# A change to a kernel

A Trainium2 kernel in raw Bass. Each change is traced through the code before it is run; then its result is given, and at the end why.

## The inputs

From the reference program:

~~~python
D_MODEL = 1024
BATCH = 1
SEQ = 256
DEPTH = 2
N_MIXERS = 2
N_GLA_LAYERS = (DEPTH + 1) // 2
N_SB_LAYERS = DEPTH // 2
D_FF = 2816
EPS = 1e-6
GLA_HEADS = 4
GLA_DK = D_MODEL // 2
GLA_DV = D_MODEL
GLA_HK = GLA_DK // GLA_HEADS
GLA_HV = GLA_DV // GLA_HEADS
GLA_GATE_RANK = 16
GLA_GATE_TAU = 16.0
GLA_CHUNK = 64
GLA_IN_COLS = GLA_DK + GLA_DK + GLA_DV + GLA_DV + GLA_GATE_RANK
SB_HEADS = 16
SB_HD = D_MODEL // SB_HEADS
SB_QBLOCK = 128
SB_IN_COLS = 3 * D_MODEL
DEPTH_2 = 1
D_MIX = D_MODEL
D_CONV = D_MIX // 2
D_ATTN = D_MIX - D_CONV
CONV_WIDTH = 3
CONV_GROUPS = 8
HEAD_DIM = 64
V_DIM = 2 * HEAD_DIM
N_HEADS = D_ATTN // V_DIM
Q_WIDTH = N_HEADS * 2 * HEAD_DIM
D_IN = 3 * D_CONV + 2 * Q_WIDTH + N_HEADS * V_DIM
Q_BLOCK = 128
N_EXPERT_GROUPS = 4
EXPERTS_PER_GROUP = 8
TOP_K = 2
D_EXPERT = D_MODEL // 2
_drawn_inputs = setup_inputs
def setup_inputs(seed=0):
    out = dict(first_inputs(seed))
    for name, value in second_inputs(seed + 1).items():
        if name != "x":
            out[name + "_2"] = value
    return out
def setup_inputs(seed=0):
    import zlib
    import numpy as np
    out = dict(_drawn_inputs(seed))
    spreads = {}
    factors = {'conv_out_g_2': 12.511,
     'q_norm_g_2': 4.094,
     'k_norm_g_2': 4.936,
     'lambda_k2_2': 3.907,
     'attn_subln_g_2': 13.408,
     'lambda_q1_2': 2.948,
     'ffn_norm_g_2': 5.352}
    for name, (base, spread) in spreads.items():
        noise = np.random.default_rng([zlib.crc32(name.encode()), seed]).standard_normal(out[name].shape)
        drawn = base * np.exp(spread * noise) if base else spread * noise
        out[name] = __import__('jax').numpy.asarray(drawn.astype(out[name].dtype))
    for name, factor in factors.items():
        out[name] = (out[name] * factor).astype(out[name].dtype)
    return out
~~~

## The kernel

This version passes the check below. Parts that the changes do not touch are left out, as marked.

~~~python
from contextlib import ExitStack
import numpy as np
import concourse.bass as bass
from concourse import mybir
F32 = mybir.dt.float32
F32R = mybir.dt.float32r
I32 = mybir.dt.int32
U32 = mybir.dt.uint32
ALU = mybir.AluOpType
ACT = mybir.ActivationFunctionType
AX = mybir.AxisListType.X
P = 128
TOKENS = 256
TT = TOKENS // P
D = 1024
KD = D // P
EPS = 1e-6
BANK = 512
SLOT = 2048
RING = 3
D_FF = 2816
CHUNK = 256
N_CHUNKS = D_FF // CHUNK
FFN_PIECES = 3 * N_CHUNKS
IN_CHUNKS = 6
IN_PIECES = 2 * IN_CHUNKS
OUT_PIECES = 4
HALF_D = 512
GLA_HEADS, GLA_K, GLA_V, GLA_RANK = 4, 128, 256, 16
GLA_TAU = 16.0
GLA_COLS = IN_CHUNKS * BANK + GLA_RANK
LEVELS = [64, 32, 16, 8, 4, 2, 1]
SB_HEADS, SB_HD = 16, 64
GROUP = 4
SB_GROUPS = SB_HEADS // GROUP
DA_HEADS, DA_HD, DA_V = 4, 64, 128
# ... lines 37 to 40 left out
GROUPS, PER_GROUP, EXPERTS = 4, 8, 32
# ... lines 42 to 47 left out
FIRST_PIECE = {}
_at = 0
for _name, _n in [("ffn0", FFN_PIECES), ("gla_in", IN_PIECES), ("gla_out", OUT_PIECES), ("ffn1", FFN_PIECES),
                  ("ffn2", FFN_PIECES), ("sb_in", IN_PIECES), ("sb_out", OUT_PIECES), ("ffn3", FFN_PIECES),
# ... lines 52 to 58 stand in the diff
        def sb(name, shape, dt=F32):
            return ctx.enter_context(nc.sbuf_tensor(name, shape, dt))
        def sem(name):
            return ctx.enter_context(nc.semaphore(name))
        raw = sb("raw", [P, RING, SLOT])
        high = sb("high", [P, RING, SLOT], F32R)
        low = sb("low", [P, RING, SLOT], F32R)
        hT_high = sb("hT_high", [P, KD, TOKENS], F32R)
        hT_low = sb("hT_low", [P, KD, TOKENS], F32R)
# ... lines 68 to 74 left out
        gain = sb("gain", [P, 2, D])
        square = sb("square", [P, D])
        proj = sb("proj", [P, TT, GLA_COLS])
        stat = sb("stat", [P, 64])
        eps = sb("eps", [P, 1])
        ident = sb("ident", [P, P])
# ... lines 81 to 89 left out
        gkw_high = sb("gkw_high", [P, KD, GLA_RANK], F32R)
        gkw_low = sb("gkw_low", [P, KD, GLA_RANK], F32R)
# ... lines 92 to 103 left out
        psum = ctx.enter_context(nc.psum_tensor("psum", [P, 8, BANK], F32))
        def banks(a, n=1):
            return psum[:, a:a + n, :].rearrange("p b n -> p (b n)")
        Y = [banks(0, 2), banks(2, 2)]
        GU = [banks(4), banks(5)]
        TURN_A = banks(6)
        TURN_X = banks(7)
        conv_rows = nc.dram_tensor("conv_rows", (TOKENS + CONV_W - 1, D_CONV), F32, kind="Internal").ap()
        landed = [sem(f"landed{i}") for i in range(2 * RING)]
# ... lines 113 to 122 stand in the diff
        a_turned, a_high, a_low = sem("a_turned"), sem("a_high"), sem("a_low")
        in_first, in_copied = sem("in_first"), [sem("in_copied0"), sem("in_copied1")]
        g = {n: sem("gla_" + n) for n in ("rank", "rank_sb", "rankT", "rankT_sb", "z", "abs", "ln", "qkT", "q_sb",
                                          "k_sb", "diff", "decay", "scaled", "scores", "kept", "out", "sq", "silu", "summed", "roots")}
        s = {n: sem("sb_" + n) for n in ("qkT", "q_sb", "k_sb", "z", "z_sb", "ln", "sp", "sums", "arg", "exp", "w",
# ... lines 128 to 137 left out
        w_in = {"gla_in": t["gla_w_in"][0], "sb_in": t["sb_w_in"][0], "mix_in": t["w_in_2"][0]}
        w_out = {"gla_out": t["gla_w_out"][0], "sb_out": t["sb_w_out"][0], "mix_out": t["w_out_2"][0]}
        ffns = [(t[f"ffn{1 + i % 2}_w_gate"][i // 2], t[f"ffn{1 + i % 2}_w_up"][i // 2],
                 t[f"ffn{1 + i % 2}_w_down"][i // 2]) for i in range(4)]
        gains = [t["ffn1_norm"][0], t["mix_norm"][0], t["ffn2_norm"][0], t["ffn1_norm"][1], t["mix_norm"][1],
                 t["ffn2_norm"][1], t["final_norm"], t["attn_norm_g_2"][0], t["ffn_norm_g_2"][0]]
        TURN_OF_NORM = {0: 0, 1: 1, 2: 3, 3: 4, 4: 5, 5: 7, 7: 8, 8: 10}
        GLA_TURN, SB_TURN, MIX_TURN = 2, 6, 9
        H_ORDER = ["n0", "n1", "gla", "n2", "n3", "n4", "sb", "n5", "n7", "mix", "n8"]
# ... lines 147 to 159 left out
        def piece_loads(sp, p, r, parts):
            slots = RING if p < MOE + RING else 2 * RING
            if p >= RING or not isinstance(r, int):
                sp.wait_ge(split, p - slots + 1 + scales_with(r, 3))
            if p == MOE + RING:
                sp.wait_ge(h_ready, 2 * H_ORDER.index("mix") + TT)
            for dst, src in parts:
                sp.dma_start(dst, src).then_inc(landed_of(p, r)[0], 16)
# ... lines 168 to 176 left out
        def product(pe, psum_out, lhs_high, lhs_low, rhs_high, rhs_low, start, stop=False):
            pe.matmul(psum_out, lhs_high, rhs_high, start=start, stop=False, skip_group_check=True)
            pe.matmul(psum_out, lhs_high, rhs_low, start=False, stop=False, skip_group_check=True)
            return pe.matmul(psum_out, lhs_low, rhs_high, start=False, stop=stop, skip_group_check=True)
        def gate_up_parts(p, w_gate, w_up, half, col):
            dst = raw_of(p).rearrange("p (k n) -> p k n", k=4)
            rows = slice(half * 4 * P, (half + 1) * 4 * P)
            return [(dst[:, :, i * CHUNK:(i + 1) * CHUNK],
                     w[rows, bass.ds(col, CHUNK)].rearrange("(k p) n -> p k n", p=P)) for i, w in enumerate((w_gate, w_up))]
# ... lines 186 to 189 left out
        def in_parts(p, w, half, n):
            dst = raw_of(p).rearrange("p (k n) -> p k n", k=4)
            src = w[half * 4 * P:(half + 1) * 4 * P, n * BANK:(n + 1) * BANK].rearrange("(k p) n -> p k n", p=P)
            return [(dst[:, 2 * i:2 * i + 2, :], src[:, 2 * i:2 * i + 2, :]) for i in range(2)]
        def four_k(buf, p):
            return buf[:, p % RING, :].rearrange("p (k n) -> p k n", k=4)
        def two_k(buf, p):
            return buf[:, p % RING, :].rearrange("p (k n) -> p k n", k=2)
        def ffn_loads(sp, i):
# ... lines 199 to 206 left out
            last = b + FFN_PIECES - 1
            piece_loads(sp, last, 0, down_parts(last, w_down, (N_CHUNKS - 1) * CHUNK))
        def in_loads(sp, name):
            for n in range(IN_CHUNKS):
                for half in range(2):
                    p = FIRST_PIECE[name] + 2 * n + half
                    piece_loads(sp, p, 0, in_parts(p, w_in[name], half, n))
        def out_loads(sp, name):
# ... lines 215 to 277 stand in the diff
                q = p + half
                pe.wait_ge(split, q + 1 + scales_with(r, 3))
                for tt in range(TT):
                    for k in range(4):
                        kk = 4 * half + k
                        tok = slice(tt * P, (tt + 1) * P)
                        ins = product(pe, GU[tt], hT_high[:, kk, tok], hT_low[:, kk, tok], four_k(high, q)[:, k, :],
                                      four_k(low, q)[:, k, :], start=kk == 0, stop=kk == KD - 1)
# ... lines 286 to 291 stand in the diff
                for k in range(2):
# ... lines 293 to 319 stand in the diff
                act.activation(gate[:, tt, :], GU[tt][:, 0:CHUNK], ACT.Silu).then_inc(gate_ready, 1)
        def gate_dve(dve, count):
            for tt in range(TT):
                dve.wait_ge(gate_ready, count + tt + 1 - 2)
                dve.tensor_tensor(act_tok[:, tt, :], gate[:, tt, :], GU[tt][:, CHUNK:2 * CHUNK],
                                  ALU.mult).then_inc(act_ready, 1)
        def flat(buf):
            return buf[:, :, :].rearrange("p k n -> p (k n)")
        def ffn_act(act, i):
            b, done = FIRST_PIECE[f"ffn{i}"], N_CHUNKS * i
# ... lines 330 to 339 left out
        def ffn_dve(dve, i):
            b, done = FIRST_PIECE[f"ffn{i}"], N_CHUNKS * i
            def chunk(p, r, number):
# ... lines 343 to 346 left out
                dve.tensor_tensor(flat(aT_low), TURN_A, flat(aT_high).bitcast(F32), ALU.subtract).then_inc(a_low, 1)
                split_piece(dve, p + 2, r)
            chunk(b + 2, 0, done + 1)
# ... lines 350 to 375 stand in the diff
                round_piece(act, b + 2 * n + 3)
# ... lines 377 to 406 stand in the diff
        def out_dve(dve, name):
# ... lines 408 to 419 left out
        grank = area.take(TT * GLA_RANK)
# ... lines 421 to 423 left out
        STEPS = [P] + LEVELS
# ... lines 425 to 439 stand in the diff
                ins = pe.transpose(TURN_X[0:GLA_RANK, tt * P:(tt + 1) * P], grank[:, tt * GLA_RANK:(tt + 1) * GLA_RANK],
                                   ident[:, :])
            ins.then_inc(g["rankT"], 1)
            for w, off in ((2, 0), (4, 512)):
                for hd in range(GLA_HEADS):
                    for tt in range(TT):
                        dst = banks(w, 2)[:, hd * TOKENS + tt * P:hd * TOKENS + (tt + 1) * P]
# ... lines 447 to 477 left out
            for hd in range(GLA_HEADS):
# ... lines 479 to 482 left out
                cols = slice(hd * GLA_V, (hd + 1) * GLA_V)
                pe.matmul(Y[0][:, cols], diag(0), v(0), start=hd % 2 == 0, stop=True, skip_group_check=True)
                pe.matmul(Y[1][:, cols], diag(1), v(1), start=hd % 2 == 0, stop=False, skip_group_check=True)
# ... lines 486 to 495 stand in the diff
                c = slice(hd * TOKENS, (hd + 1) * TOKENS)
# ... lines 497 to 500 left out
            act.activation(glog, gabs, ACT.Ln, bias=ones[:, 0:1]).then_inc(g["ln"], 1)
            act.activation(gq, banks(2, 2), ACT.Copy, scale=float(GLA_K) ** -0.5).then_inc(g["q_sb"], 1)
            for n, B in enumerate(STEPS):
# ... lines 504 to 509 left out
                act.activation(gek.rearrange("p (m n) -> p m n", **w), v[:, :, 0:B], ACT.Exp,
                               scale=-1.0 / GLA_TAU).then_inc(g["decay"], 1)
            act.wait_ge(g["out"], 1)
            for tt in range(TT):
                act.activation((square[:, :], gdiff)[tt], Y[tt], ACT.Square).then_inc(g["sq"], 1)
            for tt in range(TT):
                act.activation(gsilu[tt], proj[:, tt, 2048:3072], ACT.Silu).then_inc(g["silu"], 1)
# ... lines 517 to 523 stand in the diff
            split_piece(dve, FIRST_PIECE["gla_out"] + 2)
            dve.wait_ge(g["rankT"], 1)
            dve.tensor_copy(grankT[0:GLA_RANK, :], TURN_X[0:GLA_RANK, 0:TOKENS]).then_inc(g["rankT_sb"], 1)
# ... lines 527 to 568 left out
            for tt in range(TT):
                for hd in range(GLA_HEADS):
                    c, n = slice(hd * GLA_V, (hd + 1) * GLA_V), 24 + 4 * tt + hd
                    ins = dve.scalar_tensor_tensor(h[:, tt, c], Y[tt][:, c], stat[:, n:n + 1], gla_gain[:, :],
                                                   ALU.mult, ALU.mult)
# ... lines 574 to 580 stand in the diff
            src = banks(2 + 2 * (n % 2), 2)
# ... lines 582 to 602 left out
        def turn_columns(pe, dst, off, tiles, signal):
            for k in range(tiles):
                for tt in range(TT):
                    ins = pe.transpose(dst[:, k * TOKENS + tt * P:k * TOKENS + (tt + 1) * P],
# ... lines 607 to 613 stand in the diff
            pe.wait_ge(s["q_sb"], 1)
# ... lines 615 to 636 left out
            for gr in range(SB_GROUPS):
# ... lines 638 to 654 left out
                w, dst = sz[gr % 2], banks(6 + gr % 2)
                for i in range(GROUP):
# ... lines 657 to 660 left out
                    to = dst[:, TOKENS + i * SB_HD:TOKENS + (i + 1) * SB_HD]
                    pe.matmul(to, w[:, c * TOKENS + P:(c + 1) * TOKENS], v0, start=False, stop=False,
                              skip_group_check=True)
# ... lines 664 to 671 stand in the diff
            act.wait_ge(s["qkT"], 1)
            act.activation(sq_T, banks(0, 4), ACT.Copy, scale=float(SB_HD) ** -0.5).then_inc(s["q_sb"], 1)
            def softplus_tail(gr):
# ... lines 675 to 680 left out
                act.activation(v, v, ACT.Ln, bias=ones[:, 0:1]).then_inc(s["ln"], 1)
            softplus_tail(0)
            for gr in range(SB_GROUPS):
                if gr + 1 < SB_GROUPS:
# ... lines 685 to 691 stand in the diff
            split_piece(dve, FIRST_PIECE["sb_out"] + 2)
# ... lines 693 to 706 left out
                dve.tensor_tensor(late_part(v), late_part(v), mask, ALU.mult).then_inc(s["sp"], 1)
            copy_z(0)
            softplus(0)
            for gr in range(SB_GROUPS):
# ... lines 711 to 723 left out
                for tt in range(TT):
                    last = gr == SB_GROUPS - 1
                    ins = dve.tensor_copy(h[:, tt, gr * TOKENS:(gr + 1) * TOKENS], src[:, tt * TOKENS:(tt + 1) * TOKENS])
                    if last:
# ... lines 728 to 734 stand in the diff
        mdot = [area.take(2 * 3 * P) for _ in range(2)]
# ... lines 736 to 748 left out
# ... lines 749 to 755 stand in the diff
            pe.wait_ge(m["q_sb"], 1)
            pe.wait_ge(m["k_sb"], 1)
            def dots(hd):
                if hd >= 2:
                    pe.wait_ge(m["dots_sb"], hd - 1)
                for c in range(2):
                    rows, at, dst = slice(DA_HD * c, DA_HD * (c + 1)), hd * TOKENS, banks(2 * (hd % 2) + c)
# ... lines 763 to 768 left out
            for hd in range(DA_HEADS):
# ... lines 770 to 781 left out
# ... lines 782 to 789 stand in the diff
            wait_proj(act, "mix_in")
            act.activation(by_tile(msquare), both(QK, 2 * D_CONV), ACT.Square).then_inc(m["qk_sq"], 1)
            act.wait_ge(m["qk_sum"], 1)
            act.activation(stat[:, 0:32], stat[:, 32:64], ACT.Sqrt, scale=1.0 / DA_HD, bias=eps[:, :]).then_inc(m["qk_root"], 1)
# ... lines 794 to 806 left out
            for hd in range(DA_HEADS):
# ... lines 808 to 810 left out
                act.activation(maT[hd % 2], banks(4 + hd % 2)[:, 0:3 * P], ACT.Copy).then_inc(m["aT_sb"], 1)
# ... lines 812 to 814 left out
            act.activation(square[:, :], banks(6, 2), ACT.Square).then_inc(m["sq"], 1)
# ... lines 816 to 822 stand in the diff
            split_piece(dve, FIRST_PIECE["mix_out"] + 2)
            wait_proj(dve, "mix_in")
            dve.tensor_tensor(both(XC, D_CONV), both(XC, D_CONV), both(CG, D_CONV), ALU.mult).then_inc(m["u"], 1)
            dve.wait_ge(m["qk_sq"], 1)
            dve.tensor_reduce(stat[:, 32:64], msquare.rearrange("p (a n) -> p a n", n=DA_HD), AX, ALU.add).then_inc(m["qk_sum"], 1)
# ... lines 828 to 857 left out
                dve.tensor_scalar(stat[:, 4 + at:8 + at], stat[:, 32 + at:36 + at], -1.0, None, ALU.mult).then_inc(m["bias"], 1)
# ... lines 859 to 883 left out
            for tt in range(TT):
# ... lines 885 to 888 left out
                for hd in range(DA_HEADS):
                    c = slice(hd * DA_V, (hd + 1) * DA_V)
                    n = 16 + 4 * tt + hd
# ... lines 892 to 898 stand in the diff
# ... lines 899 to 941 left out
        count, rank = counts[:, 0:EXPERTS], counts[:, EXPERTS:]
# ... lines 943 to 952 left out
# ... lines 953 to 959 stand in the diff
        XT = hT_high[:, :, 0:P]
# ... lines 961 to 966 left out
        def route_dve(dve, step):
# ... lines 968 to 1053 left out
            dve.tensor_copy(plan_f[:, 1:1 + EXPERTS], iota[:, 0:EXPERTS])
# ... lines 1055 to 1064 stand in the diff
                                  router_high[:, k, :], router_low[:, k, :], start=tt == 0 and k == 0)
# ... lines 1066 to 1282 left out
        def moe_dve(dve, step):
# ... lines 1284 to 1339 left out
            for tt in range(TT):
                dve.tensor_tensor(x[:, tt, :], Y[tt], x[:, tt, :], ALU.add).then_inc(final, 1)
# ... lines 1342 to 1360 stand in the diff
            out_loads(sp, "sb_out")
# ... lines 1362 to 1372 stand in the diff
                sp.dma_start(out[0, tt * P:(tt + 1) * P, :], x[:, tt, :]).then_inc(stored_out, 16)
            sp.wait_ge(stored_out, TT * 16)
        @block.gpsimd
        def _(pool):
            n_steps = [0]
            def step(ins):
                n_steps[0] += 1
                ins.then_inc(pool_step, 1)
                pool.wait_ge(pool_step, n_steps[0])
# ... lines 1382 to 1415 left out
            for k in range(2, 9):
                if k - 2 != 6:
                    pool.wait_ge(h_ready, 2 * H_ORDER.index(f"n{k - 2}") + 2)
# ... lines 1419 to 1430 stand in the diff
            n_steps = [0]
            def step(ins):
                n_steps[0] += 1
                ins.then_inc(act_step, 1)
                act.wait_ge(act_step, n_steps[0])
# ... lines 1436 to 1472 stand in the diff
            n_steps = [0]
            def step(ins):
                n_steps[0] += 1
                ins.then_inc(dve_step, 1)
# ... lines 1477 to 1532 stand in the diff
        "sb_w_out", "final_norm", "attn_norm_g_2", "w_in_2", "conv_w_2", "conv_out_g_2", "q_norm_g_2", "k_norm_g_2",
# ... lines 1534 to 1549 left out
~~~

## The check

Each version is built for the chip and then run in the instruction-level simulator with its race detector on. The run must end, and the outputs must be finite and agree with the reference within bounds. A version can fail by a data race, a semaphore race, a deadlock, NaN or inf, wrong values, a read of memory that it has not written, or a refusal by the build. The simulator fills memory that was never written with NaN and refuses most reads of bytes that still belong to an earlier tile. The race detector takes semaphore waits and drains, with what follows from them, as order. Queue order serves between TensorE's matmuls and transposes, except in the row-tile case below; on another engine it does not order a compute instruction's write after an earlier compute instruction's read, whatever the distance. It also counts as data races, when nothing orders them, two engines on one PSUM bank and 32-partition quadrant, reads included; two matmuls from different row tiles of one tiling mode into one bank and quadrant; and two Pool instructions in which different Q7 cores both read or both write the same 16 partitions, the cores being counted from each operand's start partition. A wait on an engine's compute instruction covers its earlier compute instructions. Most reads of SBUF or PSUM bytes last written under another tensor's name are refused, padding included.

## Change 1, to the kernel above

~~~diff
--- before.py
+++ after.py
@@ -52,7 +52,6 @@
                   ("mix_in", IN_PIECES), ("mix_out", OUT_PIECES), ("experts", 0)]:
     FIRST_PIECE[_name] = _at
     _at += _n
-STOP = None
 def build(nc, t, out):
     ctx = ExitStack()
     with ctx:
@@ -113,10 +112,11 @@
         rounded, split, used = sem("rounded"), sem("split"), sem("used")
         consts = sem("consts")
         pool_step, dve_step, act_step = sem("pool_step"), sem("dve_step"), sem("act_step")
-        x_loaded, gain_loaded = sem("x_loaded"), [sem("gain_loaded0"), sem("gain_loaded1")]
+        x_loaded, gain_loaded = [sem("x_loaded0"), sem("x_loaded1")], [sem("gain_loaded0"), sem("gain_loaded1")]
         small_loaded, mix_loaded = sem("small_loaded"), sem("mix_loaded")
         small_high, small_low = sem("small_high"), sem("small_low")
         x_ready, squares, h_ready = sem("x_ready"), sem("squares"), sem("h_ready")
+        y_first = sem("y_first")
         roots, eps_set = sem("roots"), sem("eps_set")
         turned, turn_high, turn_low = sem("turned"), sem("turn_high"), sem("turn_low")
         gu_first, gate_ready, act_ready = sem("gu_first"), sem("gate_ready"), sem("act_ready")
@@ -215,63 +215,101 @@
             for j in range(OUT_PIECES):
                 p = FIRST_PIECE[name] + j
                 piece_loads(sp, p, 0, down_parts(p, w_out[name], j * 2 * P))
-        def norm_dve(dve, step, k, scale, last_piece):
-            for tt in range(TT):
-                if k == 0:
-                    dve.wait_ge(x_loaded, 16)
-                elif k != 7:
-                    dve.wait_ge(used, last_piece + 1)
-                    dve.scalar_tensor_tensor(x[:, tt, :], Y[tt], scale, x[:, tt, :], ALU.mult,
-                                             ALU.add).then_inc(x_ready, 1)
-            dve.wait_ge(roots, k + 1)
-            step(dve.reciprocal(stat[:, 4:6], stat[:, 2:4]))
-            for tt in range(TT):
+        X_COUNT = {1: 0, 2: 2, 3: 4, 4: 6, 5: 8, 6: 10, 8: 14}
+        Y_COUNT = {1: 0, 2: 1, 3: 2, 4: 3, 5: 4, 6: 5, 8: 6}
+        def x_count(k, tt):
+            if k == 7:
+                return X_COUNT[6] + 2 * tt + 2
+            return X_COUNT[k] + (2 * tt if k == 6 else tt) + 1
+        def norm_no(k, tt):
+            return 12 + 2 * tt + k - 6 if k in (6, 7) else 2 * k + tt
+        def add_y(dve, k, tt, scale, last_piece):
+            if tt == 0:
+                dve.wait_ge(y_first, Y_COUNT[k] + 1)
+            else:
+                dve.wait_ge(used, last_piece + 1)
+            dve.scalar_tensor_tensor(x[:, tt, :], Y[tt], scale, x[:, tt, :], ALU.mult, ALU.add).then_inc(x_ready, 1)
+        def scale_x(dve, step, k, tt):
+            dve.wait_ge(roots, norm_no(k, tt) + 1)
+            step(dve.reciprocal(stat[:, 4 + tt:5 + tt], stat[:, 2 + tt:3 + tt]))
+            if tt == 0:
                 dve.wait_ge(gain_loaded[k % 2], 16 * (k // 2 + 1))
-                to = x if k == 6 else h
-                if k != 0 and k != 7:
-                    dve.wait_ge(x_ready, X_COUNT[k] + tt + 1)
-                dve.scalar_tensor_tensor(to[:, tt, :], x[:, tt, :], stat[:, 4 + tt:5 + tt], gain[:, k % 2, :], ALU.mult,
-                                         ALU.mult).then_inc(x_ready if k == 6 else h_ready, 1)
-        X_COUNT = {1: 0, 2: 2, 3: 4, 4: 6, 5: 8, 6: 10, 8: 14}
+            if k:
+                dve.wait_ge(x_ready, x_count(k, tt))
+            to = x if k == 6 else h
+            dve.scalar_tensor_tensor(to[:, tt, :], x[:, tt, :], stat[:, 4 + tt:5 + tt], gain[:, k % 2, :], ALU.mult,
+                                     ALU.mult).then_inc(x_ready if k == 6 else h_ready, 1)
+        def norm_dve(dve, step, k, scale=1.0, last_piece=None):
+            n = TURN_OF_NORM[k]
+            if k:
+                add_y(dve, k, 0, scale, last_piece)
+            scale_x(dve, step, k, 0)
+            if k:
+                add_y(dve, k, 1, scale, last_piece)
+            turn_dve(dve, n, 0)
+            scale_x(dve, step, k, 1)
+            turn_dve(dve, n, 1)
+        def norm_6_7_dve(dve, step, last_piece):
+            n = TURN_OF_NORM[7]
+            add_y(dve, 6, 0, 0.5, last_piece)
+            scale_x(dve, step, 6, 0)
+            add_y(dve, 6, 1, 0.5, last_piece)
+            scale_x(dve, step, 7, 0)
+            scale_x(dve, step, 6, 1)
+            turn_dve(dve, n, 0)
+            scale_x(dve, step, 7, 1)
+            turn_dve(dve, n, 1)
+        def root(act, k, tt):
+            if k == 0:
+                act.wait_ge(x_loaded[tt], 16)
+            else:
+                act.wait_ge(x_ready, x_count(k, tt))
+            if norm_no(k, tt):
+                act.wait_ge(squares, norm_no(k, tt))
+            act.activation(square[:, :], x[:, tt, :], ACT.Square, accum_out=stat[:, tt:tt + 1]).then_inc(squares, 1)
+            act.wait_ge(squares, norm_no(k, tt) + 1)
+            act.activation(stat[:, 2 + tt:3 + tt], stat[:, tt:tt + 1], ACT.Sqrt, scale=1.0 / D,
+                           bias=eps[:, :]).then_inc(roots, 1)
         def norm_act(act, k):
-            for tt in range(TT):
-                if k == 0:
-                    act.wait_ge(x_loaded, 16)
-                elif k == 7:
-                    act.wait_ge(x_ready, 12 + tt + 1)
-                else:
-                    act.wait_ge(x_ready, X_COUNT[k] + tt + 1)
-                if 2 * k + tt:
-                    act.wait_ge(squares, 2 * k + tt)
-                act.activation(square[:, :], x[:, tt, :], ACT.Square,
-                               accum_out=stat[:, tt:tt + 1]).then_inc(squares, 1)
-            if k == 0:
-                act.wait_ge(eps_set, 1)
-            act.wait_ge(squares, 2 * k + TT)
-            act.activation(stat[:, 2:4], stat[:, 0:2], ACT.Sqrt, scale=1.0 / D, bias=eps[:, :]).then_inc(roots, 1)
-        def turn_pe(pe, n, who):
-            if n == 0:
+            act.wait_ge(eps_set, 1)
+            act.activation(stat[:, 60:61], eps[:, :], ACT.Sqrt)
+            if k == 6:
+                root(act, 6, 0)
+                root(act, 7, 0)
+                root(act, 6, 1)
+                turn_act(act, TURN_OF_NORM[7], 0)
+                root(act, 7, 1)
+                turn_act(act, TURN_OF_NORM[7], 1)
+                return
+            for tt in range(TT):
+                root(act, k, tt)
+                turn_act(act, TURN_OF_NORM[k], tt)
+        def turn_pe(pe, n, who, tt):
+            if n == 0 and tt == 0:
                 pe.wait_ge(consts, 1)
-            for tt in range(TT):
-                pe.wait_ge(h_ready, 2 * H_ORDER.index(who) + (TT if who in ("sb", "mix") else tt + 1))
-                for k in range(KD):
-                    dst = psum[:, 4 + k // 2, (k % 2) * TOKENS + tt * P:(k % 2) * TOKENS + (tt + 1) * P]
-                    ins = pe.transpose(dst, h[:, tt, k * P:(k + 1) * P], ident[:, :])
-                    if tt == TT - 1 and k % 2:
-                        ins.then_inc(turned, 1)
-        def turn_bank(buf, j):
-            return buf[:, 2 * j:2 * j + 2, :].rearrange("p k n -> p (k n)")
-        def turn_act(act, n):
-            for j in range(4):
-                act.wait_ge(turned, 4 * n + j + 1)
-                act.activation(turn_bank(hT_high, j), banks(4 + j), ACT.Copy).then_inc(turn_high, 1)
-        def turn_dve(dve, n):
-            for j in range(4):
-                dve.wait_ge(turn_high, 4 * n + j + 1)
-                dve.tensor_tensor(turn_bank(hT_low, j), banks(4 + j), turn_bank(hT_high, j).bitcast(F32),
+            pe.wait_ge(h_ready, 2 * H_ORDER.index(who) + tt + 1)
+            for k in range(KD):
+                ins = pe.transpose(psum[:, 4 + 2 * tt + k // 4, (k % 4) * P:(k % 4 + 1) * P], h[:, tt, k * P:(k + 1) * P],
+                                   ident[:, :])
+                if k % 4 == 3:
+                    ins.then_inc(turned, 1)
+        def turn_bank(buf, tt, j):
+            return buf[:, 4 * j:4 * j + 4, tt * P:(tt + 1) * P]
+        def bank_of_turn(tt, j):
+            return banks(4 + 2 * tt + j).rearrange("p (k n) -> p k n", n=P)
+        def turn_act(act, n, tt):
+            for j in range(2):
+                act.wait_ge(turned, 4 * n + 2 * tt + j + 1)
+                act.activation(turn_bank(hT_high, tt, j), bank_of_turn(tt, j), ACT.Copy).then_inc(turn_high, 1)
+        def turn_dve(dve, n, tt):
+            for j in range(2):
+                dve.wait_ge(turn_high, 4 * n + 2 * tt + j + 1)
+                dve.tensor_tensor(turn_bank(hT_low, tt, j), bank_of_turn(tt, j), turn_bank(hT_high, tt, j).bitcast(F32),
                                   ALU.subtract).then_inc(turn_low, 1)
-        def clear_Y(pe):
-            for b in range(4):
+        def turned_tile(pe, n, tt):
+            pe.wait_ge(turn_low, 4 * n + 2 * tt + 2)
+        def clear_Y(pe, of=range(4)):
+            for b in of:
                 pe.matmul(banks(b), zero_r[:, 0:P], zero_r[:, :], start=True, stop=True, skip_group_check=True)
         def gate_up_pe(pe, p, r, done_first):
             for half in range(2):
@@ -286,6 +324,22 @@
                     if half == 1 and tt == 0:
                         ins.then_inc(done_first, 1)
                 ins.then_inc(used, 1)
+        def first_gate_up_pe(pe, b, n, who):
+            for tt in range(TT):
+                turn_pe(pe, n, who, tt)
+                clear_Y(pe, (2 * tt, 2 * tt + 1))
+                turned_tile(pe, n, tt)
+                for half in range(2):
+                    q, tok = b + half, slice(tt * P, (tt + 1) * P)
+                    pe.wait_ge(split, q + 1)
+                    for k in range(4):
+                        kk = 4 * half + k
+                        ins = product(pe, GU[tt], hT_high[:, kk, tok], hT_low[:, kk, tok], four_k(high, q)[:, k, :],
+                                      four_k(low, q)[:, k, :], start=kk == 0, stop=kk == KD - 1)
+                    if tt == 1:
+                        ins.then_inc(used, 1)
+                    elif half == 1:
+                        ins.then_inc(gu_first, 1)
         def act_turn_pe(pe, count):
             for tt in range(TT):
                 pe.wait_ge(act_ready, count + tt + 1 - 2)
@@ -293,27 +347,27 @@
                     ins = pe.transpose(TURN_A[:, k * TOKENS + tt * P:k * TOKENS + (tt + 1) * P],
                                        act_tok[:, tt, k * P:(k + 1) * P], ident[:, :])
             ins.then_inc(a_turned, 1)
-        def down_pe(pe, p, r, count_a):
+        def down_pe(pe, p, r, count_a, last=False):
             pe.wait_ge(a_low, count_a)
             pe.wait_ge(split, p + 1 + scales_with(r, 3))
-            for k in range(2):
-                for tt in range(TT):
+            for tt in range(TT):
+                for k in range(2):
                     for n in range(2):
                         tok, cols = slice(tt * P, (tt + 1) * P), slice(n * BANK, (n + 1) * BANK)
                         ins = product(pe, Y[tt][:, cols], aT_high[:, k, tok], aT_low[:, k, tok],
                                       two_k(high, p)[:, k, cols], two_k(low, p)[:, k, cols], start=False)
+                if last and tt == 0:
+                    ins.then_inc(y_first, 1)
             ins.then_inc(used, 1)
-        def ffn_pe(pe, i, turn):
+        def ffn_pe(pe, i, turn, who):
             b, done = FIRST_PIECE[f"ffn{i}"], N_CHUNKS * i
-            clear_Y(pe)
-            pe.wait_ge(turn_low, 4 * (turn + 1))
-            gate_up_pe(pe, b, 0, gu_first)
+            first_gate_up_pe(pe, b, turn, who)
             act_turn_pe(pe, 2 * (done + 1))
             with pe.Fori(0, N_CHUNKS - 1) as c:
                 gate_up_pe(pe, b + 2, c, gu_first)
                 down_pe(pe, b + 4, c, c + (done + 1))
                 act_turn_pe(pe, c * 2 + 2 * (done + 2))
-            down_pe(pe, b + FFN_PIECES - 1, 0, done + N_CHUNKS)
+            down_pe(pe, b + FFN_PIECES - 1, 0, done + N_CHUNKS, last=True)
         def gate_act(act, first, second):
             for tt, (counter, value) in enumerate(((gu_first, first), (used, second))):
                 act.wait_ge(counter, value)
@@ -350,26 +404,33 @@
             with dve.Fori(0, N_CHUNKS - 1) as c:
                 chunk(b + 5, c, c + (done + 2))
         IN_ORDER = ["gla_in", "sb_in", "mix_in"]
-        def in_pe(pe, name, turn):
+        def in_pe(pe, name, turn, who, between=lambda n: None):
             b, done = FIRST_PIECE[name], IN_CHUNKS * IN_ORDER.index(name)
-            pe.wait_ge(turn_low, 4 * (turn + 1))
-            for n in range(IN_CHUNKS):
+            def products(n, half, tt):
+                q = b + 2 * n + half
+                pe.wait_ge(split, q + 1)
+                for k in range(4):
+                    kk, tok = 4 * half + k, slice(tt * P, (tt + 1) * P)
+                    ins = product(pe, banks(2 * (n % 3) + tt), hT_high[:, kk, tok], hT_low[:, kk, tok],
+                                  four_k(high, q)[:, k, :], four_k(low, q)[:, k, :], start=kk == 0, stop=kk == KD - 1)
+                if tt == 1:
+                    ins.then_inc(used, 1)
+                elif half == 1:
+                    ins.then_inc(in_first, 1)
+            for tt in range(TT):
+                turn_pe(pe, turn, who, tt)
+                turned_tile(pe, turn, tt)
+                for half in range(2):
+                    products(0, half, tt)
+            for n in range(1, IN_CHUNKS):
+                between(n)
                 if n >= 3:
                     for c in in_copied:
                         pe.wait_ge(c, done + n - 2)
                 for half in range(2):
-                    q = b + 2 * n + half
-                    pe.wait_ge(split, q + 1)
                     for tt in range(TT):
-                        for k in range(4):
-                            kk, tok = 4 * half + k, slice(tt * P, (tt + 1) * P)
-                            ins = product(pe, banks(2 * (n % 3) + tt), hT_high[:, kk, tok], hT_low[:, kk, tok],
-                                          four_k(high, q)[:, k, :], four_k(low, q)[:, k, :], start=kk == 0,
-                                          stop=kk == KD - 1)
-                        if half == 1 and tt == 0:
-                            ins.then_inc(in_first, 1)
-                    ins.then_inc(used, 1)
-        def in_act(act, name):
+                        products(n, half, tt)
+        def in_act(act, name, between=lambda n: None):
             b, done = FIRST_PIECE[name], IN_CHUNKS * IN_ORDER.index(name)
             for n in range(IN_CHUNKS):
                 round_piece(act, b + 2 * n + 2)
@@ -377,30 +438,40 @@
                 act.wait_ge(in_first, done + n + 1)
                 act.activation(proj[:, 0, n * BANK:(n + 1) * BANK], banks(2 * (n % 3)),
                                ACT.Copy).then_inc(in_copied[0], 1)
-        def in_dve(dve, name):
+                between(n)
+        def in_dve(dve, name, between=lambda n: None):
             b = FIRST_PIECE[name]
             for n in range(IN_CHUNKS):
                 split_piece(dve, b + 2 * n + 2)
                 split_piece(dve, b + 2 * n + 3)
                 dve.wait_ge(used, b + 2 * n + 2)
                 dve.tensor_copy(proj[:, 1, n * BANK:(n + 1) * BANK], banks(2 * (n % 3) + 1)).then_inc(in_copied[1], 1)
+                between(n)
         def wait_proj(eng, name):
             for c in in_copied:
                 eng.wait_ge(c, IN_CHUNKS * (IN_ORDER.index(name) + 1))
-        def out_pe(pe, name, turn):
+        def out_pe(pe, name, turn, who):
             b = FIRST_PIECE[name]
-            pe.wait_ge(turn_low, 4 * (turn + 1))
-            for j in range(OUT_PIECES):
+            def products(j, tt):
                 p = b + j
                 pe.wait_ge(split, p + 1)
                 for k in range(2):
-                    for tt in range(TT):
-                        for n in range(2):
-                            tok, cols = slice(tt * P, (tt + 1) * P), slice(n * BANK, (n + 1) * BANK)
-                            ins = product(pe, Y[tt][:, cols], hT_high[:, 2 * j + k, tok], hT_low[:, 2 * j + k, tok],
-                                          two_k(high, p)[:, k, cols], two_k(low, p)[:, k, cols],
-                                          start=j == 0 and k == 0, stop=j == OUT_PIECES - 1 and k == 1)
-                ins.then_inc(used, 1)
+                    for n in range(2):
+                        tok, cols = slice(tt * P, (tt + 1) * P), slice(n * BANK, (n + 1) * BANK)
+                        ins = product(pe, Y[tt][:, cols], hT_high[:, 2 * j + k, tok], hT_low[:, 2 * j + k, tok],
+                                      two_k(high, p)[:, k, cols], two_k(low, p)[:, k, cols],
+                                      start=j == 0 and k == 0, stop=j == OUT_PIECES - 1 and k == 1)
+                if tt == 1:
+                    ins.then_inc(used, 1)
+                elif j == OUT_PIECES - 1:
+                    ins.then_inc(y_first, 1)
+            for tt in range(TT):
+                turn_pe(pe, turn, who, tt)
+                turned_tile(pe, turn, tt)
+                products(0, tt)
+            for j in range(1, OUT_PIECES):
+                for tt in range(TT):
+                    products(j, tt)
         def out_act(act, name):
             for j in range(3, 6):
                 round_piece(act, FIRST_PIECE[name] + j)
@@ -425,15 +496,17 @@
         def pairs(v, B):
             return v.rearrange("p (m n) -> p m n", n=2 * B)
         def gla_pe(pe):
-            pe.wait_ge(small_low, 1)
-            pe.wait_ge(turn_low, 4 * 2)
-            for tt in range(TT):
-                for k in range(KD):
-                    tok = slice(tt * P, (tt + 1) * P)
-                    ins = product(pe, TURN_A[:, tt * GLA_RANK:(tt + 1) * GLA_RANK], hT_high[:, k, tok], hT_low[:, k, tok],
-                                  gkw_high[:, k, :], gkw_low[:, k, :], start=tt == 0 and k == 0)
-            ins.then_inc(g["rank"], 1)
-            in_pe(pe, "gla_in", 1)
+            def rank(n):
+                if n != 1:
+                    return
+                pe.wait_ge(small_low, 1)
+                for tt in range(TT):
+                    for k in range(KD):
+                        tok = slice(tt * P, (tt + 1) * P)
+                        ins = product(pe, TURN_A[:, tt * GLA_RANK:(tt + 1) * GLA_RANK], hT_high[:, k, tok], hT_low[:, k, tok],
+                                      gkw_high[:, k, :], gkw_low[:, k, :], start=tt == 0 and k == 0)
+                ins.then_inc(g["rank"], 1)
+            in_pe(pe, "gla_in", 1, "n1", rank)
             wait_proj(pe, "gla_in")
             pe.wait_ge(g["rank_sb"], 1)
             for tt in range(TT):
@@ -486,10 +559,13 @@
                 ins = pe.matmul(Y[1][:, cols], gcross[:, hd * P:(hd + 1) * P], v(0), start=False, stop=True,
                                 skip_group_check=True)
             ins.then_inc(g["out"], 1)
-            turn_pe(pe, GLA_TURN, "gla")
-            out_pe(pe, "gla_out", GLA_TURN)
+            out_pe(pe, "gla_out", GLA_TURN, "gla")
         def gla_act(act, step):
-            in_act(act, "gla_in")
+            def rank(n):
+                if n == 0:
+                    act.wait_ge(g["rank"], 1)
+                    act.activation(grank, TURN_A[:, 0:TT * GLA_RANK], ACT.Copy).then_inc(g["rank_sb"], 1)
+            in_act(act, "gla_in", rank)
             round_piece(act, FIRST_PIECE["gla_out"] + 2)
             act.wait_ge(g["z"], 1)
             for hd in range(GLA_HEADS):
@@ -517,7 +593,8 @@
             act.wait_ge(g["summed"], 1)
             act.activation(stat[:, 16:24], stat[:, 8:16], ACT.Sqrt, scale=1.0 / GLA_V,
                            bias=eps[:, :]).then_inc(g["roots"], 1)
-            turn_act(act, GLA_TURN)
+            for tt in range(TT):
+                turn_act(act, GLA_TURN, tt)
             out_act(act, "gla_out")
         def gla_dve(dve, step):
             in_dve(dve, "gla_in")
@@ -574,7 +651,8 @@
                 step(ins)
                 dve.wait_ge(g["silu"], tt + 1)
                 dve.tensor_tensor(h[:, tt, :], h[:, tt, :], gsilu[tt], ALU.mult).then_inc(h_ready, 1)
-            turn_dve(dve, GLA_TURN)
+            for tt in range(TT):
+                turn_dve(dve, GLA_TURN, tt)
             out_dve(dve, "gla_out")
         def keep(dve, n):
             dve.wait_ge(g["scores"], n + 1)
@@ -607,7 +685,7 @@
                                        proj[:, tt, off + k * P:off + (k + 1) * P], ident[:, :])
             ins.then_inc(signal, 1)
         def sb_pe(pe):
-            in_pe(pe, "sb_in", 5)
+            in_pe(pe, "sb_in", 5, "n4")
             wait_proj(pe, "sb_in")
             turn_columns(pe, banks(0, 4), 0, KD, s["qkT"])
             turn_columns(pe, banks(4, 4), D, KD, s["qkT"])
@@ -664,8 +742,7 @@
                     at = GROUP * TOKENS + c * P
                     ins = pe.matmul(to, w[:, at:at + P], v1, start=False, stop=True, skip_group_check=True)
                 ins.then_inc(s["out"], 1)
-            turn_pe(pe, SB_TURN, "sb")
-            out_pe(pe, "sb_out", SB_TURN)
+            out_pe(pe, "sb_out", SB_TURN, "sb")
         def sb_act(act, step):
             in_act(act, "sb_in")
             round_piece(act, FIRST_PIECE["sb_out"] + 2)
@@ -685,7 +762,8 @@
                     softplus_tail(gr + 1)
                 act.wait_ge(s["arg"], gr + 1)
                 act.activation(sz[gr % 2], sz[gr % 2], ACT.Exp).then_inc(s["exp"], 1)
-            turn_act(act, SB_TURN)
+            for tt in range(TT):
+                turn_act(act, SB_TURN, tt)
             out_act(act, "sb_out")
         def sb_dve(dve, step):
             in_dve(dve, "sb_in")
@@ -728,7 +806,8 @@
                         ins.then_inc(h_ready, 1)
                 if not last:
                     ins.then_inc(s["out_sb"], 1)
-            turn_dve(dve, SB_TURN)
+            for tt in range(TT):
+                turn_dve(dve, SB_TURN, tt)
             out_dve(dve, "sb_out")
         area = Area()
         mqT, mkT = area.take(1024), area.take(1024)
@@ -749,7 +828,7 @@
         def by_tile(v):
             return v.rearrange("p (a n) -> p a n", a=TT)
         def mix_pe(pe):
-            in_pe(pe, "mix_in", 8)
+            in_pe(pe, "mix_in", 8, "n7")
             pe.wait_ge(m["qk"], 1)
             turn_columns(pe, banks(0, 2), QK, DA_HEADS, m["qkT"])
             turn_columns(pe, banks(2, 2), QK + D_CONV, DA_HEADS, m["qkT"])
@@ -782,8 +861,7 @@
                 pe.matmul(banks(7)[:, col], a[:, P:2 * P], v0, start=hd == 0, stop=False, skip_group_check=True)
                 ins = pe.matmul(banks(7)[:, col], a[:, 2 * P:], v1, start=False, stop=True, skip_group_check=True)
             ins.then_inc(m["out"], 1)
-            turn_pe(pe, MIX_TURN, "mix")
-            out_pe(pe, "mix_out", MIX_TURN)
+            out_pe(pe, "mix_out", MIX_TURN, "mix")
         def mix_act(act, step):
             in_act(act, "mix_in")
             round_piece(act, FIRST_PIECE["mix_out"] + 2)
@@ -816,7 +894,8 @@
             act.wait_ge(m["sum"], 1)
             act.activation(stat[:, 32:48], stat[:, 0:16], ACT.Sqrt, scale=8.0 / D_CONV, bias=eps[:, :])
             act.activation(stat[:, 48:56], stat[:, 16:24], ACT.Sqrt, scale=1.0 / DA_V, bias=eps[:, :]).then_inc(m["root"], 1)
-            turn_act(act, MIX_TURN)
+            for tt in range(TT):
+                turn_act(act, MIX_TURN, tt)
             out_act(act, "mix_out")
         def mix_dve(dve, step):
             in_dve(dve, "mix_in")
@@ -892,7 +971,8 @@
                     ins = dve.scalar_tensor_tensor(h[:, tt, D_CONV + hd * DA_V:D_CONV + (hd + 1) * DA_V],
                                                    banks(6 + tt)[:, c], stat[:, n:n + 1], sub_gain, ALU.mult, ALU.mult)
                 ins.then_inc(h_ready, 1)
-            turn_dve(dve, MIX_TURN)
+            for tt in range(TT):
+                turn_dve(dve, MIX_TURN, tt)
             out_dve(dve, "mix_out")
         def mix_pool(pool, step):
             pool.wait_ge(x_ready, X_COUNT[5] + 2)
@@ -953,7 +1033,7 @@
         plan_f, plan = take(1 + ITEMS), take(1 + ITEMS, I32)
         y_high, y_low = flat(hT_low)[:, 0:D], flat(hT_low)[:, D:2 * D]
         spread = flat(aT_low)[:, 0:TOKENS]
-        ROUTE = banks(6)
+        ROUTE = banks(0)
         CNT = TT * (GROUPS + EXPERTS)
         SLOT_ROWS = banks(7)
         experts = [t[f"w_exp_{n}_2"].rearrange("o g e k n -> (o g e) k n") for n in ("gate", "up", "down")]
@@ -1055,10 +1135,10 @@
             step(dve.tensor_scalar(plan_f[:, 0:1], over_to[:, EXPERTS - 1:EXPERTS], EXPERTS - 1.0, None, ALU.add))
             dve.tensor_copy(plan, plan_f).then_inc(e["plan"], 1)
         def route_pe(pe):
-            turn_pe(pe, TURN_OF_NORM[8], "n8")
-            pe.wait_ge(turn_low, 4 * (TURN_OF_NORM[8] + 1))
             n = GROUPS + EXPERTS
             for tt in range(TT):
+                turn_pe(pe, TURN_OF_NORM[8], "n8", tt)
+                turned_tile(pe, TURN_OF_NORM[8], tt)
                 for k in range(KD):
                     tok = slice(tt * P, (tt + 1) * P)
                     ins = product(pe, ROUTE[:, tt * n:(tt + 1) * n], hT_high[:, k, tok], hT_low[:, k, tok],
@@ -1342,19 +1422,11 @@
         block = ctx.enter_context(nc.Block())
         @block.sync
         def _(sp):
-            sp.dma_start(x[:, :, :], t["x"][0].rearrange("(a p) n -> p a n", p=P)).then_inc(x_loaded, 16)
+            for tt in range(TT):
+                sp.dma_start(x[:, tt, :], t["x"][0, tt * P:(tt + 1) * P, :]).then_inc(x_loaded[tt], 16)
             ffn_loads(sp, 0)
-            if STOP == "ffn0":
-                for half in range(2):
-                    piece_loads(sp, 33+half, 0, in_parts(33+half, w_in["gla_in"], half, 0))
-                return
             in_loads(sp, "gla_in")
             out_loads(sp, "gla_out")
-            if STOP == "gla":
-                b = FIRST_PIECE["ffn1"]
-                for half in range(2):
-                    piece_loads(sp, b + half, 0, gate_up_parts(b + half, ffns[1][0], ffns[1][1], half, 0))
-                return
             ffn_loads(sp, 1)
             ffn_loads(sp, 2)
             in_loads(sp, "sb_in")
@@ -1362,11 +1434,6 @@
             ffn_loads(sp, 3)
             in_loads(sp, "mix_in")
             out_loads(sp, "mix_out")
-            if STOP == "mix":
-                b = FIRST_PIECE["experts"]
-                for half in range(2):
-                    piece_loads(sp, b + half, 0, gate_up_parts(b + half, ffns[1][0], ffns[1][1], half, 0))
-                return
             moe_sp(sp)
             for tt in range(TT):
                 sp.wait_ge(final, tt + 1)
@@ -1419,12 +1486,9 @@
                 else:
                     pool.wait_ge(x_ready, 14)
                 pool.dma_start(gain[:, k % 2, :], gains[k].partition_broadcast(P)).then_inc(gain_loaded[k % 2], 16)
-                if STOP == "gla" and k == 3: return
-                if STOP == "ffn0" and k == 2: return
                 if k == 7:
                     mix_pool(pool, step)
             mix_conv_pool(pool, step)
-            if STOP == "mix": return
             moe_pool(pool, step)
         @block.scalar
         def _(act):
@@ -1436,37 +1500,23 @@
             round_piece(act, 0)
             round_piece(act, 1)
             norm_act(act, 0)
-            turn_act(act, 0)
             ffn_act(act, 0)
             norm_act(act, 1)
-            if STOP == "ffn0": return
             act.wait_ge(small_loaded, 96)
             act.activation(flat(router_high), flat(router), ACT.Copy)
             act.activation(flat(gkw_high), flat(gkw), ACT.Copy).then_inc(small_high, 1)
-            turn_act(act, 1)
-            act.wait_ge(g["rank"], 1)
-            act.activation(grank, TURN_A[:, 0:TT * GLA_RANK], ACT.Copy).then_inc(g["rank_sb"], 1)
             gla_act(act, step)
             norm_act(act, 2)
-            if STOP == "gla": return
-            turn_act(act, TURN_OF_NORM[2])
             ffn_act(act, 1)
             norm_act(act, 3)
-            turn_act(act, TURN_OF_NORM[3])
             ffn_act(act, 2)
             norm_act(act, 4)
-            turn_act(act, TURN_OF_NORM[4])
             sb_act(act, step)
             norm_act(act, 5)
-            turn_act(act, TURN_OF_NORM[5])
             ffn_act(act, 3)
             norm_act(act, 6)
-            norm_act(act, 7)
-            turn_act(act, TURN_OF_NORM[7])
             mix_act(act, step)
             norm_act(act, 8)
-            if STOP == "mix": return
-            turn_act(act, TURN_OF_NORM[8])
             moe_act(act)
         @block.vector
         def _(dve):
@@ -1477,56 +1527,34 @@
                 dve.wait_ge(dve_step, n_steps[0])
             split_piece(dve, 0)
             split_piece(dve, 1)
-            norm_dve(dve, step, 0, 0, None)
-            turn_dve(dve, 0)
+            norm_dve(dve, step, 0)
             ffn_dve(dve, 0)
             norm_dve(dve, step, 1, 0.5, FIRST_PIECE["gla_in"] - 1)
-            if STOP == "ffn0": return
             dve.wait_ge(small_high, 1)
             dve.tensor_tensor(flat(router_low), flat(router), flat(router_high).bitcast(F32), ALU.subtract)
             dve.tensor_tensor(flat(gkw_low), flat(gkw), flat(gkw_high).bitcast(F32), ALU.subtract).then_inc(small_low, 1)
-            turn_dve(dve, 1)
             gla_dve(dve, step)
             norm_dve(dve, step, 2, 1.0, FIRST_PIECE["ffn1"] - 1)
-            if STOP == "gla": return
-            turn_dve(dve, TURN_OF_NORM[2])
             ffn_dve(dve, 1)
             norm_dve(dve, step, 3, 0.5, FIRST_PIECE["ffn2"] - 1)
-            turn_dve(dve, TURN_OF_NORM[3])
             ffn_dve(dve, 2)
             norm_dve(dve, step, 4, 0.5, FIRST_PIECE["sb_in"] - 1)
-            turn_dve(dve, TURN_OF_NORM[4])
             sb_dve(dve, step)
             norm_dve(dve, step, 5, 1.0, FIRST_PIECE["ffn3"] - 1)
-            turn_dve(dve, TURN_OF_NORM[5])
             ffn_dve(dve, 3)
-            norm_dve(dve, step, 6, 0.5, FIRST_PIECE["mix_in"] - 1)
-            norm_dve(dve, step, 7, 0, None)
-            turn_dve(dve, TURN_OF_NORM[7])
+            norm_6_7_dve(dve, step, FIRST_PIECE["mix_in"] - 1)
             mix_dve(dve, step)
             norm_dve(dve, step, 8, 1.0, FIRST_PIECE["experts"] - 1)
-            if STOP == "mix": return
-            turn_dve(dve, TURN_OF_NORM[8])
             moe_dve(dve, step)
         @block.tensor
         def _(pe):
-            turn_pe(pe, 0, "n0")
-            ffn_pe(pe, 0, 0)
-            if STOP == "ffn0": return
-            turn_pe(pe, 1, "n1")
+            ffn_pe(pe, 0, 0, "n0")
             gla_pe(pe)
-            if STOP == "gla": return
-            turn_pe(pe, TURN_OF_NORM[2], "n2")
-            ffn_pe(pe, 1, TURN_OF_NORM[2])
-            turn_pe(pe, TURN_OF_NORM[3], "n3")
-            ffn_pe(pe, 2, TURN_OF_NORM[3])
-            turn_pe(pe, TURN_OF_NORM[4], "n4")
+            ffn_pe(pe, 1, TURN_OF_NORM[2], "n2")
+            ffn_pe(pe, 2, TURN_OF_NORM[3], "n3")
             sb_pe(pe)
-            turn_pe(pe, TURN_OF_NORM[5], "n5")
-            ffn_pe(pe, 3, TURN_OF_NORM[5])
-            turn_pe(pe, TURN_OF_NORM[7], "n7")
+            ffn_pe(pe, 3, TURN_OF_NORM[5], "n5")
             mix_pe(pe)
-            if STOP == "mix": return
             moe_pe(pe)
 _INS = ["x", "ffn1_norm", "ffn1_w_gate", "ffn1_w_up", "ffn1_w_down", "mix_norm", "ffn2_norm", "ffn2_w_gate",
         "ffn2_w_up", "ffn2_w_down", "gla_w_in", "gla_w_gk2", "gla_b_gk", "gla_o_norm", "gla_w_out", "sb_w_in",
~~~

### Trace

**Step 1. Hunks in order.**
- `STOP` and its branches go. `x_loaded` becomes two semaphores, and `y_first` is new.
- Norms become per tile: `add_y`, `scale_x`, `root`, `norm_no`, `x_count`, and a merged norm 6/7. `stat[:, 60:61]` gets a warm-up Sqrt.
- Turns go per tile: tile 0 to banks 4,5 and tile 1 to banks 6,7, with two `turned` each.
- `clear_Y` takes a bank list; `first_gate_up_pe` is new. `down_pe` loops tiles outside and signals `y_first`.
- `in_pe` and `out_pe` run their first products per tile. The GLA rank moves between in-chunks 0 and 1.
- The gla, sb and mix turns are called per tile. `ROUTE` moves from bank 6 to bank 0, and `route_pe` interleaves turns with products.
- x is loaded by two DMAs. The engine programs call the merged helpers.

**Step 2. Turn counts and shapes.** Signals come at k=3 and k=7, so tile 0 of turn n gives 4n+1 and 4n+2, and tile 1 gives 4n+3 and 4n+4. ACT waits `4 * n + 2 * tt + j + 1`. For n=10, tt=1, j=1 that is 44, the last of 11 turns. `turn_bank` is [128,4,128], as is `bank_of_turn`. ACT reads bank 4+2tt+j, and DVE reads it only after `turn_high`. `turned_tile` waits 4n+2 or 4n+4. Every count agrees.

**Step 3. Does PE overwrite Y while DVE reads it?** Norm 1, tile 0: `add_y` reads banks 0,1 after `y_first` ≥ 1, while PE writes only `Y[1]`, banks 2,3. `clear_Y(pe, (0, 1))` follows `turn_pe`'s wait on tile 0's `h_ready`, which DVE raises after `add_y`. Banks 2,3 are cleared after tile 1's. In `in_pe`, n=0 writes bank 0 after tile 0's h and bank 1 after tile 1's; n=1 reaches banks 2,3 later still. Those waits close it.

**Step 4. `y_first` values.** Signals come from ffn0, gla_out, ffn1, ffn2, sb_out, ffn3 and mix_out: 1 to 7. `Y_COUNT[k] + 1` asks 1,2,3,4,5,6,7 for norms 1,2,3,4,5,6,8. In `down_pe(last=True)` tile 0's eight product calls finish first under the outer tile loop's order. In `out_pe`, j=3 signals after tile 0. Only one producer exists, the TensorE.

**Step 5. Norm 6/7.** The x increments are 11 (add 6,0), 12 (scale 6,0), 13 (add 6,1), 14 (scale 6,1). `x_count` gives 11, 12, 13, 14 for (6,0), (7,0), (6,1), (7,1). `norm_no` gives 12, 13, 14, 15, the order of the ACT calls; norm 8 begins at 16. Can the engines block? DVE scale 7,0 needs roots 14, and ACT root 7,0 needs x_ready 12, already given. Turn 0 needs h_ready 17, from scale 7,0. Root 7,1 needs 14, given before DVE enters turn 0. Pool's wait at x_ready 14 still covers both reads of gain slot 0. The sequence advances.

**Step 6. Reuse of stat and square.** Scale 7,0 rewrites `stat[:, 4]`, which scale 6,0 read. It waits for root 7,0, which waited for x_ready 12 from that very read. Root 7,0 rewrites `stat[:, 0]` and `stat[:, 2]` after x_ready 12, itself after DVE's roots wait. Column 5 is the same through 14. `square` is guarded by `squares` ≥ `norm_no`.

Column 60 falls within mix's `stat[:, 32:64]`. DVE writes that after `qk_sq`, which follows the norm 6 warm-up on ACT. The norm 8 warm-up follows ACT's wait on `m["sum"]`, which DVE raises after the Q/K use. Apart from the warm-ups, printed later accesses stop at column 55. Nothing reads the warm-up value. `eps` is read after `eps_set`.

**Step 7. Norm 0.** ACT waits `x_loaded[tt]` at 16 for its own tile; DVE reads that tile after `roots`, so the DMA is ordered through ACT. Each semaphore has one DMA, so no completion from the other tile fills the count. In the left-out lines any other use of `x_loaded` cannot be seen.

**Step 8. First gate-up.** `turn_pe` tile 0 fills banks 4,5; after `turn_low` 2, GU[0] (bank 4) is written. Tile 1 turns into 6,7, and GU[1] (bank 5) is written after its own wait. The old reads of banks 4 to 6 ended before `a_low`, which the preceding down waited for. `used` rises for both halves at tile 1, and `gu_first` once at tile 0. The gate on tile 1 asks for both pieces. Tile 0 now needs pieces b and b+1 split before either is used. Three ring slots hold them, and the rounding of b+1 needs only b-2 used; the visible start of `ffn_dve` at `chunk(b + 2, 0, done + 1)` places b and b+1 earlier. No cycle.

**Step 9. in_pe and rank.** n=0 tile 0 writes bank 0 and signals `in_first`, while tile 1 uses bank 1. n=2 takes banks 4,5 after all turn reads. n=3 waits `in_copied` ≥ done+1. Rank uses bank 6, released by tile 1's `turned_tile`, and `start` on its first matmul clears the bits once, so tile 1's 16 columns overwrite. PE waits `small_low`, which DVE gives after norm 1 and before `gla_dve`. ACT copies rank after chunk 0, having already rounded the pieces of chunk 1. `rank_sb` is still awaited before the transposes.

**Step 10. gla, sb and mix turns.** PE may turn tile 0 into banks 4,5 while DVE reads tile 1's source. For sb, gr=3 has source bank 7; for mix, tile 1's source is bank 7. Neither is 4 or 5. Tile 1's turn waits for the second `h_ready`. May `products(0, 0)` hit Y[0] or Y[1] while gla reads Y[1]? It writes banks 0,1, and `turned_tile` needs `turn_dve`, issued after both tiles of h. hT of tile 1 is written apart from the tile 0 slices that PE reads. For the used counts, each j signals once, at tile 1.

**Step 11. ROUTE.** Tile 0's logits would have been destroyed in bank 6 by tile 1's transposes, so bank 0 avoids that. Bank 0 was read by `add_y(8, 0)` before h_ready. Tile 1's columns start at 36 with no second `start`; the bits there are clear, so they overwrite. DVE's `add_y(8, 1)` reads banks 2,3. The remaining question is the clearing of Y in `moe_pe` against DVE's reads of `ROUTE` and of whatever lies from `CNT`. Those lines are left out, so no conflict can be shown.

**Step 12. Weighing.** The printed counts, banks and reuse all close. The riskiest new access is `ROUTE = banks(0)`: its entry is closed by the tile 0 `h_ready` wait in `turn_pe`, while its exit lies in unseen lines. If that failed, a race on bank 0 would be first. The forecast is a pass.

Verdict before the run: it passes the check (chance of passing: 75 in 100).

### Result

The version passed the check.

## Why change 1 passed

A near version deadlocked:

~~~text
DeadlockException: Deadlock detected!
simulate(): machine quiescent with 53 timeline(s) still parked — deadlock:
  core 0 I-119: parked on SemWait { wait: SyncWait { sync_type: semaphore, id: 107, ant_name: Some("split"), wait_mode: sem_ge_imm, wait_value: Some(36), wait_reg: None }, receive_overhead_ns: 0 }
  core 0 I-1772: parked on SemWait { wait: SyncWait { sync_type: semaphore, id: 106, ant_name: Some("rounded"), wait_mode: sem_ge_imm, wait_value: Some(36), wait_reg: None }, receive_overhead_ns: 7 }
[cut]
~~~

From that version to this one (the hunks that bear on the fault; 4 others are left out):

~~~diff
--- before.py
+++ after.py
@@ -223,4 +222,6 @@
                 return X_COUNT[6] + 2 * tt + 2
             return X_COUNT[k] + (2 * tt if k == 6 else tt) + 1
+        def norm_no(k, tt):
+            return 12 + 2 * tt + k - 6 if k in (6, 7) else 2 * k + tt
         def add_y(dve, k, tt, scale, last_piece):
             if tt == 0:
@@ -230,5 +231,5 @@
             dve.scalar_tensor_tensor(x[:, tt, :], Y[tt], scale, x[:, tt, :], ALU.mult, ALU.add).then_inc(x_ready, 1)
         def scale_x(dve, step, k, tt):
-            dve.wait_ge(roots, 2 * k + tt + 1)
+            dve.wait_ge(roots, norm_no(k, tt) + 1)
             step(dve.reciprocal(stat[:, 4 + tt:5 + tt], stat[:, 2 + tt:3 + tt]))
             if tt == 0:
@@ -264,8 +265,8 @@
             else:
                 act.wait_ge(x_ready, x_count(k, tt))
-            if 2 * k + tt:
-                act.wait_ge(squares, 2 * k + tt)
+            if norm_no(k, tt):
+                act.wait_ge(squares, norm_no(k, tt))
             act.activation(square[:, :], x[:, tt, :], ACT.Square, accum_out=stat[:, tt:tt + 1]).then_inc(squares, 1)
-            act.wait_ge(squares, 2 * k + tt + 1)
+            act.wait_ge(squares, norm_no(k, tt) + 1)
             act.activation(stat[:, 2 + tt:3 + tt], stat[:, tt:tt + 1], ACT.Sqrt, scale=1.0 / D,
                            bias=eps[:, :]).then_inc(roots, 1)
@@ -404,5 +405,5 @@
                 chunk(b + 5, c, c + (done + 2))
         IN_ORDER = ["gla_in", "sb_in", "mix_in"]
-        def in_pe(pe, name, turn, who):
+        def in_pe(pe, name, turn, who, between=lambda n: None):
             b, done = FIRST_PIECE[name], IN_CHUNKS * IN_ORDER.index(name)
             def products(n, half, tt):
@@ -423,4 +424,5 @@
                     products(0, half, tt)
             for n in range(1, IN_CHUNKS):
+                between(n)
                 if n >= 3:
                     for c in in_copied:
@@ -429,5 +431,5 @@
                     for tt in range(TT):
                         products(n, half, tt)
-        def in_act(act, name):
+        def in_act(act, name, between=lambda n: None):
             b, done = FIRST_PIECE[name], IN_CHUNKS * IN_ORDER.index(name)
             for n in range(IN_CHUNKS):
@@ -437,5 +439,6 @@
                 act.activation(proj[:, 0, n * BANK:(n + 1) * BANK], banks(2 * (n % 3)),
                                ACT.Copy).then_inc(in_copied[0], 1)
-        def in_dve(dve, name):
+                between(n)
+        def in_dve(dve, name, between=lambda n: None):
             b = FIRST_PIECE[name]
             for n in range(IN_CHUNKS):
@@ -493,12 +497,15 @@
             return v.rearrange("p (m n) -> p m n", n=2 * B)
         def gla_pe(pe):
-            in_pe(pe, "gla_in", 1, "n1")
-            pe.wait_ge(small_low, 1)
-            for tt in range(TT):
-                for k in range(KD):
-                    tok = slice(tt * P, (tt + 1) * P)
-                    ins = product(pe, TURN_A[:, tt * GLA_RANK:(tt + 1) * GLA_RANK], hT_high[:, k, tok], hT_low[:, k, tok],
-                                  gkw_high[:, k, :], gkw_low[:, k, :], start=tt == 0 and k == 0)
-            ins.then_inc(g["rank"], 1)
+            def rank(n):
+                if n != 1:
+                    return
+                pe.wait_ge(small_low, 1)
+                for tt in range(TT):
+                    for k in range(KD):
+                        tok = slice(tt * P, (tt + 1) * P)
+                        ins = product(pe, TURN_A[:, tt * GLA_RANK:(tt + 1) * GLA_RANK], hT_high[:, k, tok], hT_low[:, k, tok],
+                                      gkw_high[:, k, :], gkw_low[:, k, :], start=tt == 0 and k == 0)
+                ins.then_inc(g["rank"], 1)
+            in_pe(pe, "gla_in", 1, "n1", rank)
             wait_proj(pe, "gla_in")
             pe.wait_ge(g["rank_sb"], 1)
@@ -555,5 +562,9 @@
             out_pe(pe, "gla_out", GLA_TURN, "gla")
         def gla_act(act, step):
-            in_act(act, "gla_in")
+            def rank(n):
+                if n == 0:
+                    act.wait_ge(g["rank"], 1)
+                    act.activation(grank, TURN_A[:, 0:TT * GLA_RANK], ACT.Copy).then_inc(g["rank_sb"], 1)
+            in_act(act, "gla_in", rank)
             round_piece(act, FIRST_PIECE["gla_out"] + 2)
             act.wait_ge(g["z"], 1)
@@ -1509,6 +1506,4 @@
             act.activation(flat(router_high), flat(router), ACT.Copy)
             act.activation(flat(gkw_high), flat(gkw), ACT.Copy).then_inc(small_high, 1)
-            act.wait_ge(g["rank"], 1)
-            act.activation(grank, TURN_A[:, 0:TT * GLA_RANK], ACT.Copy).then_inc(g["rank_sb"], 1)
             gla_act(act, step)
             norm_act(act, 2)
~~~

The easiest break is the GLA rank handshake. ACT must wait on `g["rank"]` without withholding pieces that PE needs first. `in_act` runs `round_piece` for `b + 2` and `b + 3` (35 and 36, chunk 1) before `between(0)` waits for rank. PE runs `between(n)` before chunk 1's products, so rank needs only chunk 0, pieces 33 and 34, and `small_low`.

The near version put PE's rank products after all of `in_pe`, but kept ACT's `act.wait_ge(g["rank"], 1)` before `gla_act`. ACT then never rounded piece 35. The wait `rounded` ≥ 36 is likely DVE's `split_piece` of piece 35. The wait `split` ≥ 36 fits PE at piece 35 or the loader at piece 38; the message does not name the engine. PE never reached rank, so the cycle closed. In the kernel before the change, PE's rank products came before `in_pe`; in the version that passed they stand between its chunks 0 and 1.

The near version had a second deadlock further on (not run). With `2 * k + tt`, `root(act, 7, 0)` waits for `squares` ≥ 14 when only 13 have been given. `norm_no(7, 0)` = 13 removes it.

The deciding rule comes from the code: a wait needs a producer that does not itself depend on what the waiter does only behind that wait.

The trace in hindsight. Step 9 touched it: ACT has "already rounded the pieces of chunk 1" when it waits for rank; what decides is that PE's rank products come before chunk 1's and need only chunk 0. Step 5 rightly closed the norm 6/7 counts, 13 to 16 squares in the order of the calls.

One figure is false. Step 4 says "tile 0's eight product calls"; two `k` by two `n` make 4 calls, or 12 matmuls. The conclusion about `y_first` stands. Step 8's argument from `a_low` and "the preceding down" fits only ffn2: before ffn1 and ffn3 stands `out_pe`, whose `turned_tile` waits on `turn_low` cover the old reads of banks 4 to 7, and ffn0 has nothing before it.

Steps 7, 8 and 11 leaned on left-out lines: other uses of `x_loaded`, the rounding of piece b+1, and `moe_pe` against `ROUTE`. The pass settles these for the checker; it settles nothing about the chip.

To carry over. When one engine's products move past a stage that streams pieces, check that the consumer's wait moves too, behind the rounding of every piece needed before those products. When calls for two norms are interleaved, recount each cumulative semaphore in the new call order.
